# A change to a kernel

A Trainium2 kernel in Tile. Each change is traced through the code before it is run; then its result is given, and at the end why.

## The reference

~~~python
import numpy as np
def setup_inputs():
    num_nodes, num_edges, dim = 4096, 65536, 128
    src = np.random.randint(0, num_nodes, size=num_edges)
    dst = np.random.randint(0, num_nodes, size=num_edges)
    return {
        "node_features": np.random.randn(num_nodes, dim).astype(np.float32),
        "edge_index_src": src.astype(np.int32),
        "edge_index_dst": dst.astype(np.int32),
    }
def reference(node_features: np.ndarray, edge_index_src: np.ndarray,
              edge_index_dst: np.ndarray) -> np.ndarray:
    num_nodes, dim = node_features.shape
    output = np.zeros((num_nodes, dim), dtype=np.float32)
    for i in range(len(edge_index_src)):
        output[edge_index_dst[i]] += node_features[edge_index_src[i]]
    return output
import numpy as _np_drawn
_drawn = setup_inputs
def setup_inputs():
    _np_drawn.random.seed(219964988)
    return _drawn()
~~~

## The kernel

This version passes the check below.

~~~python
from contextlib import ExitStack
import concourse.bass as bass
import concourse.tile as tile
from concourse import bass_utils, mybir
from concourse._compat import with_exitstack
from concourse.masks import make_identity, make_lower_triangular
P = 128
F32 = mybir.dt.float32
F32R = mybir.dt.float32r
BF16 = mybir.dt.bfloat16
I32 = mybir.dt.int32
U16 = mybir.dt.uint16
OP = mybir.AluOpType
AX = mybir.AxisListType
NB = 32
NCH = 24
NJ = 22
NH = NCH // 2
NQ = NCH // 4
QH = NQ // 2
CODE0 = 0x2000
ROW0 = P + (CODE0 >> 7)
BIG = 4096.0
KG = 8
GROUPS = (4, 4, 8, 8)
STEPS = {0: [(1, 2)], 1: [(1, 2)], 2: [(1, 1)], 3: [(1, 1), (2, 1)], 4: [(2, 2)], 5: [(2, 1)],
         6: [(2, 1)], 7: [(2, 1)], 9: [(2, 1), (3, 1)], 11: [(2, 1)], 12: [(3, 2)], 13: [(3, 1)],
         14: [(3, 1)], 16: [(3, 1)], 18: [(3, 1)], 20: [(3, 1)]}
WIN = ((0, 7, 0, 64), (7, 14, 4, 100), (14, NJ, 20, P))
GE = 2
GB = 6
@with_exitstack
def kernel_body(
    ctx: ExitStack,
    tc: tile.TileContext,
    node_features: bass.AP,
    edge_index_src: bass.AP,
    edge_index_dst: bass.AP,
    out: bass.AP,
):
    nc = tc.nc
    N, D = node_features.shape
    E = edge_index_src.shape[0]
    T = E // P
    src32 = edge_index_src.tensor.reshape([E]).bitcast(I32)
    dst32 = edge_index_dst.tensor.reshape([E]).bitcast(I32)
    cst = ctx.enter_context(tc.tile_pool(name="cst", bufs=1))
    flagp = ctx.enter_context(tc.tile_pool(name="flagp", bufs=1))
    dram = ctx.enter_context(tc.tile_pool(name="dram", bufs=1, space=bass.MemoryType.DRAM))
    fmax = flagp.tile([P, 16], F32, name="fmax")
    flag_i = flagp.tile([1, 1], I32, name="flag_i")
    x3d = dram.tile([ROW0 + N, 2 * P], F32, name="x3d")
    ident = cst.tile([P, P], F32, name="ident")
    make_identity(nc, ident[:])
    with ExitStack() as fast:
        fast.enter_context(tc.manual_schedule())
        _fast(fast, tc, node_features, src32, dst32, out, ident, fmax, flag_i, x3d, T)
    over = nc.values_load(flag_i[0:1, 0:1], min_val=0, max_val=1)
    with tc.If(over > 0):
        _general(tc, node_features, edge_index_src, edge_index_dst, out, ident)
def _fast(ctx, tc, X, src32, dst32, out, ident, fmax, flag_i, x3d, T):
    nc = tc.nc
    V, S, G, PE = nc.vector, nc.scalar, nc.gpsimd, nc.tensor
    COPY = mybir.ActivationFunctionType.Copy
    RELU = mybir.ActivationFunctionType.Relu
    sb1 = ctx.enter_context(tc.tile_pool(name="sb1", bufs=1))
    sb2 = ctx.enter_context(tc.tile_pool(name="sb2", bufs=2))
    xg = ctx.enter_context(tc.tile_pool(name="xg", bufs=GB))
    ps = ctx.enter_context(tc.tile_pool(name="ps", bufs=2, space=bass.MemoryType.PSUM))
    NT = NCH * NJ
    raw = sb1.tile([P, 5 * NT], I32, name="raw", tag="c1")
    rawd = raw[:, :2 * NT].rearrange("p (t w) -> p t w", w=2)
    raws = raw[:, 2 * NT:4 * NT].rearrange("p (t w) -> p t w", w=2)
    code_i = raw[:, 4 * NT:].bitcast(U16)[:, :NT]
    sblk_i = raw[:, 4 * NT:].bitcast(U16)[:, NT:]
    nc.sync.dma_start(out=rawd[:, :T, :], in_=bass.AP(dst32, 0, [[2 * T, P], [2, T], [1, 2]]))
    nc.scalar.dma_start(out=raws[:, :T, :], in_=bass.AP(src32, 0, [[2 * T, P], [2, T], [1, 2]]))
    V.memset(rawd[:, T:, :], 4096)
    V.memset(raws[:, T:, :], 0)
    NX = 4
    BX = NB // NX
    xf = []
    for i in range(NX):
        xf.append(xg.tile([P, BX, P], F32, name="xf", tag="xg"))
        nc.sync.dma_start(out=xf[i][:], in_=X[i * BX * P:(i + 1) * BX * P, :].rearrange(
            "(s p) f -> p s f", p=P))
    identb = sb1.tile([P, P], BF16, name="identb")
    before = sb1.tile([P, P], BF16, name="before")
    ones = sb1.tile([P, P], BF16, name="ones")
    early = sb1.tile([P, P], BF16, name="early")
    minus = sb1.tile([P, 1], F32, name="minus")
    one = sb1.tile([P, 1], F32, name="one")
    iota = sb1.tile([P, P], U16, name="iota")
    iotas = sb1.tile([P, P], U16, name="iotas")
    V.tensor_copy(out=identb[:], in_=ident[:])
    G.memset(ones[:], 1.0)
    G.affine_select(out=before[:], in_=ones[:], pattern=[[1, P]], base=0,
                    channel_multiplier=-1, compare_op=OP.is_gt, fill=0.0)
    G.affine_select(out=early[:], in_=before[:], pattern=[[1, P]], base=0,
                    channel_multiplier=-1, compare_op=OP.not_equal, fill=BIG)
    G.memset(minus[:], -BIG)
    G.memset(one[:], 1.0)
    G.iota(iota[:], pattern=[[1, P]], base=0, channel_multiplier=0)
    G.iota(iotas[:], pattern=[[1, P]], base=CODE0 >> 7, channel_multiplier=0)
    psi = ps.tile([P, 2, P // 2], I32, name="psi", tag="psi", bufs=1)
    V.tensor_copy(out=psi[:, 0], in_=iota[:].bitcast(I32))
    V.tensor_copy(out=psi[:, 1], in_=iotas[:].bitcast(I32))
    piota, piotas = psi[:, 0].bitcast(U16), psi[:, 1].bitcast(U16)
    p1 = [sb1.tile([P, 2, NJ, P], BF16, name=f"p1{i}", tag=f"t2{i}") for i in range(2)]
    for t in p1:
        for j0, j1, m0, m1 in WIN:
            if m0 > 0:
                G.memset(t[:, :, j0:j1, :m0], 0.0)
            if m1 < P:
                G.memset(t[:, :, j0:j1, m1:], 0.0)
    zero = p1[0][:, 0, :1, 64:]
    zrow = p1[0][:].bitcast(F32)[:, :, :4, 32:]
    for r in (slice(0, P), slice(P, ROW0)):
        for i in range(2):
            nc.sync.dma_start(
                out=x3d[r, i * P:(i + 1) * P].rearrange("p (j m) -> p j m", j=4),
                in_=zrow[:r.stop - r.start, i])
    NL = NJ * 4
    d_lo = raw[:, :2 * NT].bitcast(U16).rearrange("p (t w) -> p t w", w=4)[:, :, 0]
    s_lo = raw[:, 2 * NT:4 * NT].bitcast(U16).rearrange("p (t w) -> p t w", w=4)[:, :, 0]
    kd = sb1.tile([P, NQ, NL, 2], U16, name="kd", tag="K0")
    kb = sb1.tile([P, NQ, NL, 2], BF16, name="kb", tag="K1")
    ka = sb1.tile([P, NQ, NL, 2], U16, name="ka", tag="K2")
    kab = ka[:].bitcast(BF16)
    def by_quad(t):
        return t.rearrange("p (j q l) -> p q j l", q=NQ, l=4)
    def dst_keys(q):
        V.tensor_single_scalar(
            out=kd[:, q].rearrange("p (j l) k -> p j l k", l=4),
            in_=by_quad(d_lo)[:, q, :, :, None].to_broadcast([P, NJ, 4, 2]),
            scalar=7, op=OP.logical_shift_right)
    def codes():
        V.tensor_scalar(out=code_i, in0=s_lo, scalar1=127, scalar2=7,
                        op0=OP.bitwise_and, op1=OP.logical_shift_left)
        V.scalar_tensor_tensor(out=code_i, in0=d_lo, scalar=127, in1=code_i,
                               op0=OP.bitwise_and, op1=OP.bitwise_or)
        V.tensor_single_scalar(out=sblk_i, in_=s_lo, scalar=7, op=OP.logical_shift_right)
        for t, v, bias in ((ka, code_i, CODE0), (kb, sblk_i, 1)):
            for k in range(2):
                S.activation(out=t[:, :, :, k].rearrange("p q (j l) -> p q j l", l=4),
                             in_=by_quad(v), func=COPY, bias=float(bias))
    xr = [sb1.tile([P, NB // 2, 2, P], F32R, name=f"xr{h}") for h in range(2)]
    def x_part(i, v):
        blks = slice(i % 2 * BX, (i % 2 + 1) * BX)
        if v == 0:
            S.copy(out=xr[i // 2][:, blks, 0, :], in_=xf[i][:])
        else:
            for h in range(2):
                bs = slice(i % 2 * BX + h * BX // 2, i % 2 * BX + (h + 1) * BX // 2)
                G.tensor_tensor(out=xr[i // 2][:, bs, 1, :], op=OP.subtract,
                                in0=xf[i][:, h * BX // 2:(h + 1) * BX // 2],
                                in1=xr[i // 2][:, bs, 0, :])
            at = ROW0 + i * BX * P
            nc.sync.dma_start(
                out=x3d[at:at + BX * P, :].rearrange("(s p) w -> p s w", p=P),
                in_=xr[i // 2][:, blks, :, :].rearrange("p s v f -> p s (v f)").bitcast(F32))
    oh1, sums, rank1, v1 = {}, {}, {}, {}
    def onehot(dst, keys2, n, m=P, io=None, m0=0):
        io = (piota if io is None else io)[:, None, m0:m0 + m].to_broadcast([P, n, m])
        V.tensor_tensor(
            out=dst.rearrange("p i (m k) -> p i m k", k=2),
            in0=io.rearrange("p i (m k) -> p i m k", k=2),
            in1=keys2[:, :, None, :].to_broadcast([P, n, m // 2, 2]), op=OP.is_equal)
    def oh1q(q):
        return oh1[q // 2][:, q % 2]
    def oh1s(q):
        if q % 2 == 0:
            oh1[q // 2] = sb1.tile([P, 2, NL, NB], BF16, name="oh1", tag=f"o{q // 2}")
        onehot(oh1q(q), kd[:, q], NL, NB)
        pst = ps.tile([P, 512], F32, name="pst", tag="pso")
        for j in range(NJ):
            PE.matmul(out=pst[:, j:j + 1],
                      lhsT=oh1q(q)[:, 4 * j:4 * j + 4, :].rearrange("p l b -> p (l b)"),
                      rhs=ones[:, :1], start=True, stop=True)
        sums[q] = pst
    def scan(q):
        pst = sums[q]
        sums[q] = sb2.tile([P, NJ], BF16, name="sums")
        V.tensor_tensor_scan(out=sums[q][:], data0=ones[:, :NJ], data1=pst[:, :NJ], initial=0.0,
                             op0=OP.mult, op1=OP.add)
    def counts(q):
        cum = sb1.tile([P, NB, NL], BF16, name="cum", tag=f"c{q % 2}")
        for j0 in range(0, NJ, 4):
            n = min(4, NJ - j0)
            psc = ps.tile([P, 512], F32, name="psc", tag="psA")
            PE.matmul(out=psc[:, :n * P], lhsT=early[:],
                      rhs=oh1q(q)[:, 4 * j0:4 * (j0 + n), :].rearrange("p t b -> p (t b)"),
                      start=True, stop=j0 + n == 1)
            for j in range(max(j0, 1), j0 + n):
                PE.matmul(out=psc[:, (j - j0) * P:(j - j0 + 1) * P],
                          lhsT=sums[q][:, j - 1:j].to_broadcast([P, P]), rhs=identb[:],
                          start=False, stop=j == j0 + n - 1)
            S.activation(out=cum[:, :, 4 * j0:4 * (j0 + n)], func=RELU, bias=minus[:],
                         in_=psc[:, :n * P].rearrange("p (t b) -> p b t", b=NB))
            yield
        psr = ps.tile([P, 512], F32, name="psr", tag="pso")
        for b in range(NB):
            PE.matmul(out=psr[:, :NL], lhsT=identb[:], rhs=cum[:, b, :],
                      start=b == 0, stop=b == NB - 1)
        rank1[q] = sb2.tile([P, 4, NJ, 2], BF16, name="rank1", bufs=3)
        for k in range(2):
            S.copy(out=rank1[q][:, :, :, k], in_=psr[:, :NL].rearrange("p (j l) -> p l j", l=4))
    def count(q, n=99):
        for _ in range(n):
            next(counting[q], None)
    counting = [counts(q) for q in range(NQ)]
    def spread1(q):
        v1[q] = sb1.tile([P, NL, 2, NB], BF16, name="v1", tag=f"A{q % 2}")
        for k, key in ((0, kab), (1, kb[:])):
            V.tensor_tensor(
                out=v1[q][:, :, k, :].rearrange("p t (b k) -> p t b k", k=2),
                in0=oh1q(q).rearrange("p t (b k) -> p t b k", k=2),
                in1=key[:, q, :, None, :].to_broadcast([P, NL, NB // 2, 2]), op=OP.mult)
    def place(q):
        at = (q % 2 * QH + q // 2) * 4
        return slice(at, at + 4)
    sa = sb1.tile([P, NCH, NB], BF16, name="sa")
    sbk = sb1.tile([P, NCH, NB], BF16, name="sbk")
    def move1(q, meanwhile):
        psm = ps.tile([P, 512], F32, name="psm", tag="misc", bufs=1)
        for l in range(4):
            t = p1[l // 2]
            n = len([j for j in range(NJ) if j * NCH + q * 4 + l < T])
            for j0, j1, m0, m1 in WIN:
                j1 = min(j1, n)
                onehot(t[:, l % 2, j0:j1, m0:m1], rank1[q][:, l, j0:j1], j1 - j0, m1 - m0, m0=m0)
            meanwhile(l)
            for j in range(n):
                PE.matmul(out=psm[:, l * 64:(l + 1) * 64], lhsT=t[:, l % 2, j, :],
                          rhs=v1[q][:, 4 * j + l].rearrange("p k b -> p (k b)"),
                          start=j == 0, stop=j == n - 1)
        pv = psm[:, :256].rearrange("p (l k b) -> p l k b", l=4, k=2)
        S.copy(out=sa[:, place(q), :], in_=pv[:, :, 0, :])
        S.copy(out=sbk[:, place(q), :], in_=pv[:, :, 1, :])
    gidx = sb1.tile([P, NCH, KG], I32, name="gidx")
    gkey = sb1.tile([P, NCH, KG, 2], U16, name="gkey")
    gslo = sb1.tile([P, NCH, KG], U16, name="gslo")
    def gather_keys(q):
        cs = place(q)
        code = sa[:, cs, :KG].bitcast(U16)
        V.tensor_single_scalar(out=gslo[:, cs, :], in_=code, scalar=7, op=OP.logical_shift_right)
        V.tensor_single_scalar(out=gkey[:, cs, :, :], scalar=127, op=OP.bitwise_and,
                               in_=code[:, :, :, None].to_broadcast([P, 4, KG, 2]))
        V.scalar_tensor_tensor(out=gidx[:, cs, :], in0=sbk[:, cs, :KG], scalar=float(P),
                               in1=gslo[:, cs, :], op0=OP.mult, op1=OP.add)
    rows, ohg, psg, done = {}, {}, {}, []
    def gather(d, q):
        t = xg.tile([P, 4, 2 * P], F32R, name="rows", tag="xg")
        for l in range(4):
            G.indirect_dma_start(
                out=t[:, l, :], out_offset=None, in_=x3d[:, :],
                in_offset=bass.IndirectOffsetOnAxis(ap=gidx[:, place(q).start + l, d:d + 1],
                                                    axis=0))
        rows[d, q] = t
    def gather_key(d, q):
        oh = sb2.tile([P, 4, P], BF16, name="ohg", bufs=3)
        onehot(oh[:], gkey[:, place(q), d, :], 4)
        ohg[d, q] = sb1.tile([P, 4, P], F32R, name="ohgf", tag=f"K{keyed % 3}")
        S.copy(out=ohg[d, q][:], in_=oh[:])
    def gather_sum(d, q):
        oh = ohg.pop((d, q))
        if q == 0:
            psg[d] = ps.tile([P, 512], F32, name="psg", tag="psg")
        t = rows.pop((d, q))
        for l in range(4):
            PE.matmul(out=psg[d][:, :2 * P], lhsT=oh[:, l, :], rhs=t[:, l, :],
                      start=q == 0 and l == 0, stop=q == NQ - 1 and l == 3)
        if q == NQ - 1:
            evacuate(d, psg.pop(d))
    def evacuate(d, pso):
        res = sb2.tile([P, 2, P], F32, name="res", bufs=3)
        S.copy(out=res[:].rearrange("p v f -> p (v f)"), in_=pso[:, :2 * P])
        done.append((d, res))
    def finish():
        for d, res in done:
            V.tensor_tensor(out=res[:, 0], in0=res[:, 0], in1=res[:, 1], op=OP.add)
            nc.sync.dma_start(out=out[d * P:(d + 1) * P, :], in_=res[:, 0])
        done.clear()
    order = [(d, q) for q in range(NQ) for d in range(GE)]
    order += [(d, q) for d in range(GE, KG) for q in range(NQ)]
    issued, keyed, summed, ready = 0, 0, 0, 0
    def issue(n):
        nonlocal issued
        while issued < min(n, ready):
            gather(*order[issued])
            issued += 1
    def prepare(n):
        nonlocal keyed
        while keyed < min(n, ready):
            gather_key(*order[keyed])
            keyed += 1
    def add_up(n):
        nonlocal summed
        prepare(n)
        while summed < min(n, ready):
            issue(summed + GB)
            gather_sum(*order[summed])
            summed += 1
    def serve(q):
        nonlocal ready
        gather_keys(q)
        ready = GE * (q + 1)
        issue(summed + GB)
    for q in range(3):
        dst_keys(q)
    x_part(0, 0)
    x_part(0, 1)
    oh1s(0)
    x_part(1, 0)
    x_part(1, 1)
    codes()
    oh1s(1)
    scan(0)
    for q in range(3, NQ):
        dst_keys(q)
    count(0, 6)
    scan(1)
    oh1s(2)
    x_part(2, 0)
    x_part(2, 1)
    count(0)
    spread1(0)
    scan(2)
    count(1, 2)
    oh1s(3)
    count(1)
    x_part(3, 0)
    x_part(3, 1)
    def during(q):
        def step(l):
            if l == 0:
                if q + 2 < NQ and q == 0:
                    count(2, 2)
                return
            if l == 1:
                if q + 3 < NQ:
                    scan(q + 3)
                if q >= 2:
                    serve(q - 1)
            if l == 3 and q == 1:
                serve(0)
            if q + 2 < NQ:
                count(q + 2, 2)
        return step
    for q in range(NQ):
        move1(q, during(q))
        if q + 2 < NQ:
            count(q + 2)
        if q + 4 < NQ:
            oh1s(q + 4)
        if q + 1 < NQ:
            spread1(q + 1)
        if q >= 4:
            add_up(2 * q - 6)
    p2 = sb1.tile([P, 2, NCH, P], BF16, name="p2", tag="o2")
    p2b = [p2[:, i] for i in range(2)]
    for t in p2b:
        for h in range(2):
            S.copy(out=t[:, h * NH:(h + 1) * NH, (1 - h) * 64:(2 - h) * 64],
                   in_=zero.to_broadcast([P, NH, 64]))
    first = [KG + sum(GROUPS[:g]) for g in range(len(GROUPS))]
    keys2 = {}
    def pass2(g):
        d0, gd = first[g], GROUPS[g]
        kk = 4 if gd % 4 == 0 else 2
        gk = gd // kk
        shape = [P, NCH, gk, NB, kk]
        W = NB * gd
        T2 = {}
        def flat2(t):
            return t.rearrange("p c i s k -> p c (i s k)")
        def tiles():
            if g == 0:
                both = sb1.tile([P, 2] + shape[1:], BF16, name="vc2", tag="o0")
                T2["v"], T2["c"] = both[:, 0], both[:, 1]
                T2["o"] = sb1.tile(shape, BF16, name="oh2", tag="o1")[:]
            else:
                T2["o"] = sb1.tile(shape, BF16, name="oh2", tag="c0")[:]
                T2["v"] = sb1.tile(shape, BF16, name="v2", tag="c1")[:]
                T2["c"] = sb1.tile(shape, BF16, name="cum2", tag="o1")[:]
        def buckets():
            tiles()
            ds = slice(d0, d0 + gd)
            for s in range(NB):
                V.tensor_single_scalar(
                    out=T2["o"][:, :, :, s, :], scalar=float(s + 1), op=OP.is_equal,
                    in_=sbk[:, :, ds].rearrange("p c (i k) -> p c i k", k=kk))
        def before_all():
            psb = ps.tile([P, 512], F32, name="psb", tag="misc", bufs=1)
            for h in range(2):
                for c in range(NH):
                    PE.matmul(out=psb[:, h * W:(h + 1) * W], lhsT=before[:],
                              rhs=flat2(T2["o"])[:, h * NH + c], start=c == 0, stop=c == NH - 1)
            for h in range(2):
                S.copy(out=flat2(T2["c"])[:, h * NH], in_=psb[:, h * W:(h + 1) * W])
        def payloads():
            for i in range(gk):
                V.tensor_tensor(out=T2["v"][:, :, i], in0=T2["o"][:, :, i], op=OP.mult,
                                in1=sa[:, :, None, d0 + kk * i:d0 + kk * i + kk].to_broadcast(
                                    [P, NCH, NB, kk]))
        def running():
            cums = flat2(T2["c"]).rearrange("p (h c) w -> p h c w", h=2)
            ohs2 = flat2(T2["o"]).rearrange("p (h c) w -> p h c w", h=2)
            for c in range(1, NH):
                V.tensor_tensor(out=cums[:, :, c], in0=cums[:, :, c - 1], in1=ohs2[:, :, c - 1],
                                op=OP.add)
        def masked():
            V.tensor_tensor(out=flat2(T2["c"]), in0=flat2(T2["c"]), in1=flat2(T2["o"]), op=OP.mult)
        def ranks():
            psr = ps.tile([P, 512], F32, name="psr2", tag="misc", bufs=1)
            for s in range(NB):
                PE.matmul(out=psr[:, :NCH * gd], lhsT=identb[:],
                          rhs=T2["c"][:, :, :, s, :].rearrange("p c i k -> p (c i) k"),
                          start=s == 0, stop=s == NB - 1)
            T2["r"] = sb2.tile([P, gd, NCH, 2], BF16, name="rank2")
            for k in range(2):
                S.copy(out=T2["r"][:, :, :, k],
                       in_=psr[:, :NCH * gd].rearrange("p (c d) -> p d c", d=gd))
        def permutations(i):
            if i == 0:
                T2["pa"] = sb2.tile([P, gd, NB], BF16, name="pa")
                keys2[g] = [sb2.tile([P, gd, NB, 2], U16, name=n) for n in ("slo2", "dlo2")]
            for d in range(i, i + 2):
                for h in range(2):
                    cs = slice(h * NH, (h + 1) * NH)
                    onehot(p2b[d % 2][:, cs, h * 64:h * 64 + 64], T2["r"][:, d, cs], NH, 64)
        def permuted(i):
            ps2 = ps.tile([P, 512], F32, name="ps2", tag="misc", bufs=1)
            for d in range(i, i + 2):
                for c in range(NCH):
                    PE.matmul(out=ps2[:, d % 2 * NB:(d % 2 + 1) * NB],
                              lhsT=p2b[d % 2][:, c, :], rhs=T2["v"][:, c, d // kk, :, d % kk],
                              start=c == 0, stop=c == NCH - 1)
            S.copy(out=T2["pa"][:, i:i + 2],
                   in_=ps2[:, :2 * NB].rearrange("p (d s) -> p d s", d=2))
        def pair_keys(i):
            pau = T2["pa"][:, i:i + 2].bitcast(U16).rearrange("p d s -> p (d s)")[
                :, :, None].to_broadcast([P, 2 * NB, 2])
            for t, arg, op in zip(keys2[g], (7, 127), (OP.logical_shift_right, OP.bitwise_and)):
                V.tensor_single_scalar(out=t[:, i:i + 2].rearrange("p d s k -> p (d s) k"),
                                       in_=pau, scalar=arg, op=op)
            if i == 0:
                V.tensor_reduce(out=fmax[:, g:g + 1], in_=T2["r"][:, :, :, 0], op=OP.max,
                                axis=AX.XY)
        pairs = [tuple(lambda f=f, i=i: f(i) for f in (permutations, permuted, pair_keys))
                 for i in range(0, gd, 2)]
        return [(buckets, before_all), (payloads,), (running,), (masked, ranks)] + pairs
    def onehots(g, i):
        oh = sb1.tile([P, 2, NB, P], BF16, name="oh", tag=f"t2{(first[g] + i) % 2}")
        for k, io in ((0, piotas), (1, piota)):
            onehot(oh[:, k], keys2[g][k][:, i], NB, io=io)
        return oh[:, 0], oh[:, 1]
    def blocks(k, oh, a):
        psa = ps.tile([P, 512], F32, name="psa", tag="psA")
        for i in range(4):
            s = k * 4 + i
            PE.matmul(out=psa[:, i * P:(i + 1) * P], lhsT=oh[0][:, s, :], rhs=oh[1][:, s, :],
                      start=True, stop=True)
        S.copy(out=a[:, k * 4:k * 4 + 4, :], in_=psa[:].rearrange("p (s m) -> p s m", s=4))
    def product(k, a, pso):
        for s in range(k * 4, k * 4 + 4):
            PE.matmul(out=pso[:, :2 * P], lhsT=a[:, s, :],
                      rhs=xr[s // 16][:, s % 16, :, :].rearrange("p v f -> p (v f)"),
                      start=s == 0, stop=s == NB - 1)
    def flag():
        ng = len(GROUPS)
        full = sb1.tile([P, NCH * NB], BF16, name="full", tag="o0")
        V.tensor_single_scalar(out=full[:], in_=sbk[:].rearrange("p c b -> p (c b)"), scalar=0.5,
                               op=OP.is_gt)
        V.tensor_reduce(out=fmax[:, ng:ng + 1], in_=full[:], op=OP.add, axis=AX.X)
        V.tensor_scalar(out=fmax[:, :ng], in0=fmax[:, :ng], scalar1=63.5, scalar2=float(2 * P * T),
                        op0=OP.is_gt, op1=OP.mult)
        fall = sb1.tile([P, 1], F32, name="fall")
        V.tensor_reduce(out=fall[:], in_=fmax[:, :ng + 1], op=OP.add, axis=AX.X)
        psf = ps.tile([P, 512], F32, name="psf", tag="misc", bufs=1)
        PE.matmul(out=psf[:1, :1], lhsT=fall[:], rhs=one[:], start=True, stop=True)
        V.tensor_single_scalar(out=flag_i[:], in_=psf[:1, :1], scalar=float(P * T),
                               op=OP.not_equal)
    todo = [pass2(g) for g in range(len(GROUPS))]
    def run(fs):
        for f in fs:
            f()
    run(todo[0].pop(0))
    serve(NQ - 1)
    for _ in range(3):
        run(todo[0].pop(0))
    add_up(7)
    vec, mat, keys = todo[0].pop(0)
    vec()
    mat()
    ready = len(order)
    prepare(9)
    keys()
    vec, mat, keys = todo[0].pop(0)
    vec()
    oh = onehots(0, 0)
    mat()
    keys()
    add_up(9)
    prev = None
    pending = []
    n0 = summed
    flat_slots = [(g, i) for g, gd in enumerate(GROUPS) for i in range(gd)]
    slots = len(flat_slots)
    for slot, (g, i) in enumerate(flat_slots):
        n = n0 + (len(order) - n0) * (slot + 1) // slots
        run(pending)
        steps = [todo[pg].pop(0) for pg, k in STEPS.get(slot, ()) for _ in range(k)]
        pending = [f for st in steps for f in st[2:]]
        prepare(n)
        cur = oh
        if slot + 1 < slots:
            oh = onehots(*flat_slots[slot + 1])
        run(st[0] for st in steps)
        finish()
        a = sb1.tile([P, NB, P], F32R, name="a", tag=f"A{slot % 2}")
        pso = ps.tile([P, 512], F32, name="pso", tag="pso")
        for k in range(0, 8, 2):
            blocks(k, cur, a)
            blocks(k + 1, cur, a)
            if prev is not None:
                product(k, prev[1], prev[2])
                product(k + 1, prev[1], prev[2])
        if prev is not None:
            evacuate(prev[0], prev[2])
        run(st[1] for st in steps if len(st) > 1)
        add_up(n)
        prev = (first[g] + i, a, pso)
        if slot == slots - 2:
            flag()
    finish()
    for k in range(8):
        product(k, prev[1], prev[2])
    evacuate(prev[0], prev[2])
    finish()
def _general(tc, X, edge_src, edge_dst, out, ident):
    nc = tc.nc
    N, D = X.shape
    E = edge_src.shape[0]
    with ExitStack() as ctx:
        sb = ctx.enter_context(tc.tile_pool(name="gsb", bufs=1))
        ps = ctx.enter_context(tc.tile_pool(name="gps", bufs=1, space=bass.MemoryType.PSUM))
        strictL = sb.tile([P, P], F32, name="strictL")
        make_lower_triangular(nc, strictL[:], val=1.0, diag=False)
        zt = sb.tile([P, D], F32, name="zt")
        nc.vector.memset(zt[:], 0.0)
        for i in range(N // P):
            nc.gpsimd.dma_start(out=out[i * P:(i + 1) * P, :], in_=zt[:])
        idx = []
        for name, e in (("src", edge_src), ("dst", edge_dst)):
            h = e.tensor.reshape([E]).bitcast(I32)
            idx.append(bass.AP(h, 0, [[2 * P, E // P], [2, P], [1, 1]]))
        with tc.For_i(0, E // P, 1) as j:
            src_col = sb.tile([P, 1], I32, name="src_col")
            dst_col = sb.tile([P, 1], I32, name="dst_col")
            nc.gpsimd.dma_start(out=src_col[:], in_=idx[0][bass.ds(j, 1)].rearrange("o p w -> (o p) w"))
            nc.gpsimd.dma_start(out=dst_col[:], in_=idx[1][bass.ds(j, 1)].rearrange("o p w -> (o p) w"))
            rows = sb.tile([P, D], F32, name="rows")
            nc.gpsimd.indirect_dma_start(
                out=rows[:], out_offset=None, in_=X[:, :],
                in_offset=bass.IndirectOffsetOnAxis(ap=src_col[:, :1], axis=0))
            dst_f = sb.tile([P, 1], F32, name="dst_f")
            nc.vector.tensor_copy(out=dst_f[:], in_=dst_col[:])
            dst_t = ps.tile([P, P], F32, name="dst_t")
            nc.tensor.transpose(out=dst_t[:], in_=dst_f[:].to_broadcast([P, P]), identity=ident[:])
            dst_row = sb.tile([P, P], F32, name="dst_row")
            nc.vector.tensor_copy(out=dst_row[:], in_=dst_t[:])
            same = sb.tile([P, P], F32, name="same")
            nc.vector.tensor_tensor(out=same[:], in0=dst_f[:].to_broadcast([P, P]),
                                    in1=dst_row[:], op=OP.is_equal)
            earlier = sb.tile([P, P], F32, name="earlier")
            nc.vector.tensor_tensor(out=earlier[:], in0=same[:], in1=strictL[:], op=OP.mult)
            cnt = sb.tile([P, 1], F32, name="cnt")
            nc.vector.tensor_reduce(out=cnt[:], in_=earlier[:], op=OP.add, axis=AX.X)
            first = sb.tile([P, 1], F32, name="first")
            nc.vector.tensor_single_scalar(out=first[:], in_=cnt[:], scalar=0.0, op=OP.is_equal)
            sums = ps.tile([P, D], F32, name="sums")
            nc.tensor.matmul(out=sums[:], lhsT=same[:], rhs=rows[:], start=True, stop=True)
            m = sb.tile([P, D], F32, name="m")
            nc.vector.tensor_copy(out=m[:], in_=sums[:])
            use_f = sb.tile([P, 1], F32, name="use_f")
            nc.vector.tensor_scalar(out=use_f[:], in0=dst_f[:], scalar1=float(-N), scalar2=None,
                                    op0=OP.add)
            nc.vector.tensor_scalar(out=use_f[:], in0=use_f[:], scalar1=first[:, :1],
                                    scalar2=float(N), op0=OP.mult, op1=OP.add)
            use = sb.tile([P, 1], I32, name="use")
            nc.vector.tensor_copy(out=use[:], in_=use_f[:])
            nc.gpsimd.indirect_dma_start(
                out=out[:, :], out_offset=bass.IndirectOffsetOnAxis(ap=use[:, :1], axis=0),
                in_=m[:], in_offset=None, compute_op=OP.add, bounds_check=N - 1,
                oob_is_err=False)
_INS = ['node_features', 'edge_index_src', 'edge_index_dst']
_OUTS = [((4096, 128), 'float32')]
def kernel(**inputs):
    import numpy as _np
    import concourse.bacc as _bacc
    import concourse.tile as _tile
    from concourse import mybir as _mybir
    from concourse.bass_utils import run_bass_kernel_spmd as _run
    nc = _bacc.Bacc("TRN2", target_bir_lowering=False, num_devices=1)
    arrays, args = {}, []
    for name in _INS:
        a = _np.ascontiguousarray(inputs[name])
        if a.dtype.kind in "iu":
            a = a.astype(_np.int64)
        arrays[f"in_{name}_dram"] = a
        args.append(nc.dram_tensor(f"in_{name}_dram", a.shape, _mybir.dt.from_np(a.dtype), kind="ExternalInput").ap())
    for i, (shape, dtype) in enumerate(_OUTS):
        dt = _mybir.dt.from_np(_np.dtype(dtype))
        args.append(nc.dram_tensor(f"out_{i}_dram", shape, dt, kind="ExternalOutput").ap())
    with _tile.TileContext(nc) as tc:
        kernel_body(tc, *args)
    r = _run(nc, [arrays], core_ids=[0])
    got = tuple(r.results[0][f"out_{i}_dram"] for i in range(len(_OUTS)))
    return got[0]
~~~

## The check

Each version is built for the chip and then run in the instruction-level simulator with its race detector on. The run must end, and the outputs must be finite and agree with the reference within bounds. A version can fail by a data race, a semaphore race, a deadlock, NaN or inf, wrong values, a read of memory that it has not written, or a refusal by the build. The simulator fills memory that was never written with NaN and refuses most reads of bytes that still belong to an earlier tile. Tile gives a tile its slot at its first write; tiles of one tag take their slots in the order in which the code first writes them, while other ready work may be reordered; a deadlock over slots is found when the kernel is built.

## Change 1, to the kernel above

~~~diff
--- before.py
+++ after.py
@@ -23,7 +23,7 @@
 BIG = 4096.0
 KG = 8
 GROUPS = (4, 4, 8, 8)
-STEPS = {0: [(1, 2)], 1: [(1, 2)], 2: [(1, 1)], 3: [(1, 1), (2, 1)], 4: [(2, 2)], 5: [(2, 1)],
+STEPS = {0: [(1, 1)], 1: [(1, 1)], 2: [(1, 1), (2, 1)], 3: [(2, 1)], 4: [(2, 1)], 5: [(2, 1)],
          6: [(2, 1)], 7: [(2, 1)], 9: [(2, 1), (3, 1)], 11: [(2, 1)], 12: [(3, 2)], 13: [(3, 1)],
          14: [(3, 1)], 16: [(3, 1)], 18: [(3, 1)], 20: [(3, 1)]}
 WIN = ((0, 7, 0, 64), (7, 14, 4, 100), (14, NJ, 20, P))
@@ -102,9 +102,12 @@
     G.memset(one[:], 1.0)
     G.iota(iota[:], pattern=[[1, P]], base=0, channel_multiplier=0)
     G.iota(iotas[:], pattern=[[1, P]], base=CODE0 >> 7, channel_multiplier=0)
-    psi = ps.tile([P, 2, P // 2], I32, name="psi", tag="psi", bufs=1)
+    iota4 = sb1.tile([P, NB, 4], U16, name="iota4")
+    G.iota(iota4[:], pattern=[[1, NB], [0, 4]], base=1, channel_multiplier=0)
+    psi = ps.tile([P, 3, P // 2], I32, name="psi", tag="psi", bufs=1)
     V.tensor_copy(out=psi[:, 0], in_=iota[:].bitcast(I32))
     V.tensor_copy(out=psi[:, 1], in_=iotas[:].bitcast(I32))
+    V.tensor_copy(out=psi[:, 2], in_=iota4[:].rearrange("p s k -> p (s k)").bitcast(I32))
     piota, piotas = psi[:, 0].bitcast(U16), psi[:, 1].bitcast(U16)
     p1 = [sb1.tile([P, 2, NJ, P], BF16, name=f"p1{i}", tag=f"t2{i}") for i in range(2)]
     for t in p1:
@@ -447,8 +450,41 @@
             if i == 0:
                 V.tensor_reduce(out=fmax[:, g:g + 1], in_=T2["r"][:, :, :, 0], op=OP.max,
                                 axis=AX.XY)
+        def buckets4():
+            tiles()
+            V.tensor_tensor(
+                out=T2["o"][:, :, 0], op=OP.is_equal,
+                in0=psi[:, 2].bitcast(U16).rearrange("p (s k) -> p s k", k=4)[
+                    :, None].to_broadcast([P, NCH, NB, 4]),
+                in1=sbk[:, :, None, d0:d0 + 4].to_broadcast([P, NCH, NB, 4]))
+        def column_sums():
+            T2["p"] = ps.tile([P, 512], F32, name="pst2", tag="misc", bufs=1)
+            for c in range(NCH):
+                PE.matmul(out=T2["p"][:, c:c + 1], lhsT=flat2(T2["o"])[:, c], rhs=ones[:, :1],
+                          start=True, stop=True)
+        def sums_to_each():
+            T2["s"] = sb2.tile([P, NCH], BF16, name="sums2")
+            for h in range(2):
+                cs = slice(h * NH, (h + 1) * NH)
+                V.tensor_tensor_scan(out=T2["s"][:, cs], data0=ones[:, :NH], initial=0.0,
+                                     data1=T2["p"][:, cs], op0=OP.mult, op1=OP.add)
+        def counts_ranks():
+            for c0 in range(0, NCH, 4):
+                psc = ps.tile([P, 512], F32, name="psc2", tag="psA")
+                cs = [c for c in range(c0, c0 + 4) if c % NH]
+                PE.matmul(out=psc[:], lhsT=early[:], start=True, stop=False,
+                          rhs=flat2(T2["o"])[:, c0:c0 + 4].rearrange("p c w -> p (c w)"))
+                for c in cs:
+                    PE.matmul(out=psc[:, (c - c0) * P:(c - c0 + 1) * P],
+                              lhsT=T2["s"][:, c - 1:c].to_broadcast([P, P]), rhs=identb[:],
+                              start=False, stop=c == cs[-1])
+                S.activation(out=flat2(T2["c"])[:, c0:c0 + 4].rearrange("p c w -> p (c w)"),
+                             in_=psc[:], func=RELU, bias=minus[:])
+            ranks()
         pairs = [tuple(lambda f=f, i=i: f(i) for f in (permutations, permuted, pair_keys))
                  for i in range(0, gd, 2)]
+        if gd == 4:
+            return [(buckets4, column_sums), (payloads,), (sums_to_each, counts_ranks)] + pairs
         return [(buckets, before_all), (payloads,), (running,), (masked, ranks)] + pairs
     def onehots(g, i):
         oh = sb1.tile([P, 2, NB, P], BF16, name="oh", tag=f"t2{(first[g] + i) % 2}")
@@ -487,21 +523,27 @@
             f()
     run(todo[0].pop(0))
     serve(NQ - 1)
-    for _ in range(3):
-        run(todo[0].pop(0))
-    add_up(7)
+    load0 = todo[0].pop(0)
+    run(todo[0][0][:1])
+    run(load0)
+    run(todo[0].pop(0)[1:])
+    more, load1 = todo[1].pop(0), todo[1].pop(0)
+    run(more[:1])
+    add_up(6)
+    run(load1)
     vec, mat, keys = todo[0].pop(0)
     vec()
     mat()
+    run(more[1:])
     ready = len(order)
-    prepare(9)
+    prepare(8)
     keys()
     vec, mat, keys = todo[0].pop(0)
     vec()
     oh = onehots(0, 0)
     mat()
     keys()
-    add_up(9)
+    add_up(8)
     prev = None
     pending = []
     n0 = summed
~~~

### Trace

Step 1, the hunks in order.
- STEPS: group 1 gets one step at each of slots 0, 1 and 2. Group 2 gets one at each of slots 2 to 7, then 9 and 11.
- `iota4` (sb1, 256 B per partition) is added, and `psi` grows to `[P, 3, 64]` I32.
- pass2 gains `buckets4`, `column_sums` (PSUM tile `pst2`, tag "misc", bufs=1), `sums_to_each` (`sums2`, sb2) and `counts_ranks` (`psc2`, tag "psA"). They replace four steps with three when `gd == 4`, that is, groups 0 and 1.
- The prologue is reordered: group 1's first two steps move ahead of the slots, and the `add_up`/`prepare` limits become 6, 8, 8.

Step 2, `psi` and `iota4`. Three rows of 64 int32 take 768 B, inside one 2 KiB bank. `G.iota(iota4[:], pattern=[[1, NB], [0, 4]], base=1)` writes s+1 four times per s, all 128 uint16 values. VectorE copies it as 64 4-byte words, which meets the 4-byte PSUM write rule. The readers come after `V.tensor_copy(out=psi[:, 2], ...)`. SBUF growth is 256 B plus two 48 B `sums2` buffers before padding, which is small.

Step 3, `buckets4` operands. The output `T2["o"][:, :, 0]` is `[P, 24, 32, 4]`; gk = 1, so index 0 is the only i. in0 is PSUM uint16 and in1 is SBUF bf16 `sbk[:, :, None, d0:d0+4]`. That is one PSUM tensor input, as the Trainium skill's PSUM page requires. Comparing s+1 with sbk gives the same one-hot as `scalar=float(s + 1)`. Group 0 has d0 = 8 and group 1 has d0 = 12, both inside NB = 32.

Step 4, does `counts_ranks` give the old masked ranks? `column_sums` puts the sum over partitions of column w in `p[w, c]`, for c = 0..23. The scans restart at c = 0 and c = 12. For c0 = 0, cs = [1, 2, 3]; for c0 = 8, [8, 9, 10, 11]; for c0 = 12, [13, 14, 15]. The matmul with `early` starts the whole 512-column bank, so its clear covers every later add. Each add contributes `s[n, c-1]` to every row. `early` holds BIG on the diagonal, so ReLU with bias −4096 leaves the rank where the one-hot is 1 and zero elsewhere. The values agree with the old `running` plus `masked`.

Step 5, tags of group 0. `oh2` takes o1, and `both` takes o0. Group 1's `cum2` also takes o1, but it is first written in `counts_ranks(1)`, at slot 0. By then group 0's `oh2` has had its last reads, in `payloads` and `counts_ranks(0)`. Group 1's `oh2` in c0 and `v2` in c1 follow the finished `cum` and `raw` users. Those slots are free.

Step 6, the "misc" slot for group 0. Order: `column_sums(0)` writes `pst2`; `run(todo[0][0][:1])` is `sums_to_each(0)`, which reads it; `run(todo[0].pop(0)[1:])` is `counts_ranks(0)`, whose `psr2` then takes the slot and is copied out. Nothing waits on a later instruction.

Step 7, the "misc" slot for group 1. `more` is `(buckets4, column_sums)` and `load1` is `(payloads,)`. After both pops todo[1] is [(sums_to_each, counts_ranks), pair 0, pair 2]. The code order is:
- `vec(); mat()`: `permuted(0)` of group 0 takes misc as `ps2`; ScalarE copies it to `pa`.
- `run(more[1:])`: `column_sums(1)` takes misc as `pst2`, with 24 matmuls.
- `keys()`: VectorE reads `pa[0:2]`.
- `vec()`: `permutations(2)`; then `onehots(0, 0)`.
- `mat()`: `permuted(2)` of group 0 asks for misc as a new `ps2`.
- `keys()`: VectorE `pair_keys(2)` reads `pa[2:4]`.

Who reads `pst2` of group 1 before that second `mat()`? Its only reader is `sums_to_each(1)`, through `data1=T2["p"][:, cs]`. It is run by `run(st[0] for st in steps)` at slot 0, because `STEPS[0] = [(1, 1)]`. That is after the prologue's `add_up(8)`.

Step 8, closing the chain. PE: the first matmul of `permuted(2)` waits for the single misc buffer, hence for VectorE's `sums_to_each(1)`. VectorE in written order: `pair_keys(2)` precedes `sums_to_each(1)`. `pair_keys(2)` waits for ScalarE's copy `out=T2["pa"][:, i:i + 2]`, which waits for the `ps2` matmuls on PE. PE waits on VectorE, VectorE on ScalarE, and ScalarE on PE. VectorE's queue is strict FIFO by the Trainium skill's PSUM page, so the chip would not pass the scan ahead.

Step 9, could the scheduler lift `sums_to_each(1)` over `pair_keys(2)`? No data dependence forbids it: its inputs are `ones` and `pst2`, and `sums2` has two buffers. The body, however, is built under `tc.manual_schedule()`, and its hand interleaving of steps makes sense only if written order holds per engine. The inner rule of that mode is not printed; this is the remaining doubt. If order is kept, the slot cycle is certain.

Step 10, the remaining places. Group 1's pairs are at slots 1 and 2, with keys run as pending at slots 2 and 3; `onehots(1, 0)` is at slot 3 and `onehots(1, 2)` at slot 5, both later. Group 2 has eight steps and eight entries. Its `v2` in c1 is written at slot 3, after `permuted` of group 1 at slot 2. `n0 = 8` leaves 40 sums over 24 slots, at most 2 per slot, within the three K tags and six row buffers.

Step 11, weighing. The arithmetic, operands and other tags hold. The one fault is the single misc buffer held by `pst2` of group 1 across `permuted(2)`, whose result VectorE must consume before it reaches the releasing scan. The forecast is a deadlock over that slot, found at build.

Verdict before the run: it deadlocks (chance of passing: 12 in 100).

### Result

The version deadlocked.

~~~text
DeadlockException: Deadlock detected!
Tile ps2_1839 (needed by I-1840, InstMatmult from kernel.py::439) is waiting for a slot of tag 'misc' of pool 'ps' (bufs=1); all of that tag's slots are held by pst2_1796.
Tile rows_1908 (needed by I-1911, InstDMACopy from kernel.py::258) is waiting for a slot of tag 'xg' of pool 'xg' (bufs=6); all of that tag's slots are held by rows_1414, rows_1463, rows_1559, rows_1612, rows_1721, rows_1891.
If the tiles on a line above must be live at the same time, raise bufs= for their tag or give some of them another tag.
  line 658, in kernel: with _tile.TileContext(nc) as tc:
~~~

## Trying a fix

Steps 7 and 8 found this: `pst2_1796` is group 1's `column_sums` tile and `ps2_1839` group 0's `permuted(2)` tile, both on `misc` with bufs=1. The six held `rows` are its consequence, since PE cannot reach their sums. `column_sums(1)` must follow `permuted(2)`.

~~~diff
--- before.py
+++ after.py
@@ -535,5 +535,4 @@
     vec()
     mat()
-    run(more[1:])
     ready = len(order)
     prepare(8)
@@ -543,4 +542,5 @@
     oh = onehots(0, 0)
     mat()
+    run(more[1:])
     keys()
     add_up(8)
~~~

After the move, `pst2` of group 1 takes `misc` once ScalarE has copied `ps2` out. The next user is `psr2` in slot 0, behind `sums_to_each(1)`, and nothing between them needs `misc`. No buffer is added. The sums at limits 6, 8, 8 keep six row buffers and three K tags sufficient. A hidden fault in the new rank arithmetic or in the reduced `STEPS` would only show now, but both recount correctly. Chance of passing: 88 in 100.

The patched version passed the check.

The pass confirms that the build now orders every "misc" tile and that the change's new rank arithmetic stays within the check's bounds; the patched version was not run on a chip. The patch cures the fault and gives up only the head start of `column_sums(1)` over group 0's `permuted(2)`. "`column_sums(1)` must follow `permuted(2)`" above is stricter than the rule: writing `sums_to_each(1)` before the last `keys()` would also break the cycle, though no run tested it.

## Why change 1 failed

The rule comes from the stated check: a tile takes its slot at its first write, and one tag's tiles are first written in the order of the code. With `bufs=1`, a tile's last reader must therefore not depend on the next tile of the tag.

Before the change, each step that wrote a "misc" tile also read it out: `before_all`, `ranks` and `permuted` each end in `S.copy` calls. The change split writing and reading between `column_sums` and `sums_to_each`, so the slot stays held from one to the other.

On a chip. The build stops while the instructions are being ordered, so no program exists and nothing reaches a chip.

The trace in hindsight. The forecast of a deadlock was right. Steps 7 and 8 decided it: the reader of `pst2` lies beyond the second `mat()`, and VectorE must first pass `pair_keys(2)`.

Step 4 is false in "The values agree with the old `running` plus `masked`". The old code counts all chunks of the half in earlier partitions, then earlier chunks of the same partition. The new code counts all partitions of the half's earlier chunks, then earlier partitions of the same chunk. Single ranks differ; both number each bucket's entries within a half from 0 without repeats, so the sums differ only in order, and the patched version passed.

Step 9 rested on the unprinted rule of `tc.manual_schedule()`; the result shows that the scan was not lifted to free the slot.

To carry over. When work is moved ahead in a hand-ordered kernel with a `bufs=1` tag, list that tag's tiles in written order and check that each one's last reader does not wait for the next tile, neither through its data nor through an instruction written ahead of it on its own engine.
